# Two-layer hybrid encoder of gated delta rule and differential attention

A Trainium2 kernel in Tile, and a series of changes to it. Each change is traced through the code, then its result is given.

For each of `DEPTH` layers the kernel normalizes 256 tokens, projects them through column blocks of `w_in`, runs a bidirectional gated delta rule and eight differential-attention heads, gates both branches and adds the output projection to `xt`. Each weight tile that `weights` yields is loaded by `nc.sync`, split by ScalarE and VectorE into `hi` and `lo`, and multiplied in three matmuls that accumulate in a PSUM bank, which `evac` then reads. The delta rule writes 32-row blocks of a triangular inverse to `udr`, joins them in `merges` and applies them in `chunks`. Tile derives the semaphores from the tiles' accesses; pool tags with a few slots share SBUF, and `tc.issue_after` edges steer the order on an engine.

## The inputs

The reference program's inputs, by name, type and shape:

~~~text
x: float32 [1, 256, 1024]
positions: int32 [1, 256]
norm_w: float32 [2, 1024]
w_in: float32 [2, 1024, 10272]
conv_w: float32 [2, 5, 3072]
a_log: float32 [2, 2, 8]
dt_bias: float32 [2, 2, 8]
gdn_norm_w: float32 [2, 128]
diff_lambda: float32 [2, 4, 64]
diff_subln_w: float32 [2, 128]
w_pa: float32 [2, 1024, 1024]
w_pb: float32 [2, 1024, 1024]
w_out: float32 [2, 1024, 1024]
final_norm_w: float32 [1024]
~~~

## The kernel

This version passes the check below. Parts that the changes do not touch are left out, as marked.

~~~python
import math
from contextlib import ExitStack, nullcontext
import concourse.bass as bass
import concourse.tile as tile
from concourse import mybir
from concourse._compat import with_exitstack
F32 = mybir.dt.float32
F32R = mybir.dt.float32r
I32 = mybir.dt.int32
AF = mybir.ActivationFunctionType
ALU = mybir.AluOpType
AX = mybir.AxisListType
PSUM = bass.MemoryType.PSUM
DRAM = bass.MemoryType.DRAM
P = 128
DM = 1024
KT = DM // P
SEQ = 256
NM = SEQ // P
DEPTH = 2
NH = 8
TAPS = 5
DH = 64
RD = 8
EPS = 1e-6
HP = None
WARM = 1
BIG = -1.0e30
INV_FREQ = [
# ... lines 30 to 38 left out
TWO_PI_A = 6.28125
TWO_PI_B = 1.93500518798828125e-3
TWO_PI_C = 2.0 * math.pi - TWO_PI_A - TWO_PI_B
C_QA, C_KA, C_VA, C_AB, C_ZA = 0, 1024, 2048, 3072, 3104
C_QB, C_KB, C_VB, C_ZB, C_GA, C_GB = 4128, 5152, 6176, 7200, 8224, 9248
# ... lines 44 to 62 left out
):
    nc = tc.nc
    V, S, G, T = nc.vector, nc.scalar, nc.gpsimd, nc.tensor
    def pool(name, bufs=1, space=None):
        kw = {} if space is None else {"space": space}
        return ctx.enter_context(tc.tile_pool(name=name, bufs=bufs, **kw))
# ... lines 69 to 77 left out
    def bank(name):
        return ps_m.tile([P, 512], F32, tag="m", name=name)
    def banks2(name):
        return [ps_p.tile([P, 512], F32, tag="p", name=f"{name}{i}") for i in range(2)]
    def bank_c(name):
        return ps_c.tile([P, 512], F32, tag="c", name=name)
    def mid(ap, n):
        return ap.unsqueeze(1).to_broadcast([ap.shape[0], n] + list(ap.shape[1:]))
    def last(ap, n):
        return ap.unsqueeze(ap.ndim).to_broadcast(list(ap.shape) + [n])
    mark = {}
    ident = const.tile([P, P], F32, name="ident")
    tri = const.tile([P, 2, P], F32, name="tri")
# ... lines 91 to 93 left out
    id2 = const.tile([64, 32], F32, name="id2")
    V.tensor_tensor(id2, ident[0:64, 0:32], ident[0:64, 32:64], ALU.add)
    G.memset(tri, 1.0)
    for d, sg in ((0, 1), (1, -1)):
        G.affine_select(out=tri[:, d, :], in_=tri[:, d, :], compare_op=ALU.is_ge,
                        fill=0.0, base=0, pattern=[[sg, P]], channel_multiplier=-sg)
    mhalf = const.tile([P, 16], F32, name="mhalf")
    phalf = const.tile([P, 16], F32, name="phalf")
    G.memset(mhalf, -0.5)
    G.memset(phalf, 0.5)
    pos_i = const.tile([P, NM], I32, name="pos_i")
    with nc.allow_non_contiguous_dma(reason="one position per partition"):
        G.dma_start(out=pos_i, in_=positions.rearrange("o (m p) -> p (o m)", p=P))
    def e4(name, tag):
        return [big.tile([P, NM, 512], F32, tag=tag, name=f"{name}_{i}", bufs=2) for i in range(2)]
    def heads4(ap):
        return ap.rearrange("p (h e) -> p h e", e=P)
    def rsqrt_rows(dst, src, scale, n, power=None):
        pre = small.tile([P, 16], F32, tag="rspre", name="rspre")
        G.tensor_scalar(pre[:, :n], src, scale, EPS, ALU.mult, ALU.add)
        mark["pow"] = G.tensor_tensor(dst, pre[:, :n], (power or mhalf)[:, :n], ALU.pow).ins
    def norm_row(w_row, nm):
        row = work.tile([P, DM], F32, tag="w4c", name=f"wr_{nm}", bufs=3)
        nc.scalar.dma_start(out=row[0:1, :], in_=w_row.unsqueeze(0))
        wb = [bank(f"wb_{nm}{i}") for i in range(2)]
        for i in range(2):
            T.matmul(wb[i], tri[0:1, 0, :], row[0:1, 512 * i : 512 * i + 512], start=True, stop=True)
        return wb
    def norm_weights(w_row, nm):
        wb = work.tile([P, DM], F32, tag="w4c", name=f"wb_{nm}", bufs=3)
        nc.sync.dma_start(out=wb, in_=w_row.partition_broadcast(P))
        return [wb[:, :512], wb[:, 512:]]
    def norm_tiles(nm, m):
        return (work.tile([P, DM], F32, tag="w4c", name=f"h_{nm}{m}", bufs=3),
                small.tile([P, 1], F32, tag="xr", name=f"xr_{nm}{m}"),
                small.tile([P, 2], F32, tag="xss", name=f"xss_{nm}{m}"))
    def norm_factor(xt_, m, h, r, ss, halves_):
        for i in halves_:
            sq = S.activation(h[:, 512 * i : 512 * i + 512], xt_[i][:, m, :], AF.Square,
                              accum_out=ss[:, i : i + 1]).ins
        V.tensor_tensor(r, ss[:, 0:1], ss[:, 1:2], ALU.add)
        rsqrt_rows(r, r, 1.0 / DM, 1)
        return sq
    def normed(xt_, wb, m, nm, after=None):
        h, r, ss = norm_tiles(nm, m)
        sq = norm_factor(xt_, m, h, r, ss, range(2))
        for i in range(2):
            cs = slice(512 * i, 512 * i + 512)
            with behind(after):
                hh = V.scalar_tensor_tensor(h[:, cs], xt_[i][:, m, :], r, wb[i],
                                            ALU.mult, ALU.mult).ins
        mark["norm", m] = sq, hh
        return h
    def split_T(dst, src, m, nm, bank=bank, w=None):
        pt = bank(f"pt_{nm}{m}")
        for j in range(4):
            tr = T.transpose(pt[:, j * P : (j + 1) * P], src[:, j, :], ident).ins
        mark["turn"] = tr
        ptv = pt.rearrange("p (j t) -> p j t", j=4)
        hi = dst[:, 0, :, m * P : (m + 1) * P]
        lo = dst[:, 1, :, m * P : (m + 1) * P]
        if w is None:
            a_ = S.copy(hi, ptv).ins
            mark["split"] = a_, V.tensor_tensor(lo, ptv, hi.bitcast(F32), ALU.subtract).ins
        else:
            S.activation(hi, ptv, AF.Copy, scale=w)
            V.scalar_tensor_tensor(lo, ptv, w, hi.bitcast(F32), ALU.mult, ALU.subtract)
    def pair(nm):
        return [big.tile([P, 2, 4, SEQ], F32R, tag="p8", name=f"{nm}_{i}", bufs=4) for i in range(2)]
    def behind(ins):
        return nullcontext() if ins is None else tc.issue_after(ins)
    def weights(w, c0, n, nm, homes=(None,) * 4, ahead=True, later=None, spare=()):
        for kp in range(4):
            act, dve = (later or {}).get(kp, (None, None))
            with tc.high_priority(offset=HP) if ahead and homes[kp] is None else nullcontext():
                if homes[kp] is not None:
                    hi, lo = homes[kp][:, 0], homes[kp][:, 1]
                else:
                    hi = wpool.tile([P, 2, 512], F32R, tag="hi", name=f"hi_{nm}{kp}", bufs=2)
                    lo = wpool.tile([P, 2, 512], F32R, tag="lo", name=f"lo_{nm}{kp}", bufs=2)
                if kp in spare:
                    raw = work.tile([P, 2, 512], F32, tag="w4a", name=f"raw_{nm}{kp}", bufs=2)
                else:
                    raw = wpool.tile([P, 2, 512], F32, tag="raw", name=f"raw_{nm}{kp}", bufs=3)
                nc.sync.dma_start(
                    out=raw[:, :, :n],
                    in_=w[kp * 256 : (kp + 1) * 256, c0 : c0 + n].rearrange("(k p) c -> p k c", p=P))
                with behind(act):
                    S.copy(hi[:, :, :n], raw[:, :, :n])
                with behind(dve):
                    V.tensor_tensor(lo[:, :, :n], raw[:, :, :n], hi[:, :, :n].bitcast(F32),
                                    ALU.subtract)
            for k in range(2):
                yield 2 * kp + k, hi[:, k, :n], lo[:, k, :n]
    def proj_tm(act, w, c0, n, evac, nm, places=(None,) * 4):
        accs = banks2(f"pp_{nm}")
        for kt, hi, lo in weights(w, c0, n, nm, places):
            for m in range(NM):
                ts_ = slice(m * P, (m + 1) * P)
                o = accs[m][:, :n]
                T.matmul(o, act[kt // 4][:, 0, kt % 4, ts_], hi, start=kt == 0, stop=False)
                T.matmul(o, act[kt // 4][:, 0, kt % 4, ts_], lo, start=False, stop=False)
                mark["proj"] = T.matmul(o, act[kt // 4][:, 1, kt % 4, ts_], hi, start=False,
                                        stop=kt == KT - 1).ins
        for m in range(NM):
            evac(m, accs[m][:, :n])
    def homes(tags, nm):
        for tag, n in tags:
            t_ = big.tile([P, n, 2, 2, 512], F32R, tag=tag, name=f"w{tag}_{nm}")
            for k in range(n):
                yield t_[:, k]
    def proj_by_tile(act, w, c0, evac, nm, places, later=None, turn=None, spare=(), between=None):
        accs = banks2(f"pp_{nm}")
        ws = []
        parts = weights(w, c0, 512, nm, places, ahead=False, later=later, spare=spare)
        if between is None:
            ws.extend(parts)
        for m in range(NM):
            ts_ = slice(m * P, (m + 1) * P)
            o = accs[m]
            for kt in range(KT):
                if len(ws) == kt:
                    if kt == 2:
                        between()
                    ws.append(next(parts))
                hi, lo = ws[kt][1:]
                if kt == 6 and turn and turn(m):
                    mark["proj"] = turn(m)
                ah, al = (act[kt // 4][:, part, kt % 4, ts_] for part in range(2))
                for a_, w_ in ((ah, hi), (ah, lo), (al, hi)):
                    with behind(mark.get("proj")):
                        mark["proj"] = T.matmul(o, a_, w_, start=kt == 0 and a_ is ah and w_ is hi,
                                                stop=kt == KT - 1 and a_ is al).ins
            evac(m, o)
            yield
    def proj_fm(act, w, c0, evac, nm):
        accs = [a.rearrange("p (b t) -> p b t", b=2) for a in banks2(f"pf_{nm}")]
        for kt, hi, lo in weights(w, c0, 512, nm, later=mark.pop("later", None)):
# ... lines 232 to 245 left out
    halves = (slice(0, 64), slice(64, P))
    def silu2(dst, ps):
        S.activation(dst, ps, AF.Tanh, scale=0.5)
        V.scalar_tensor_tensor(dst, dst, 1.0, ps, ALU.add, ALU.mult)
    def srcdst(d, mm):
        return (2 * mm, 2 * mm + 1) if d == 0 else (2 * mm + 1, 2 * mm)
    U_ = big.tile([P, 2, 16, P], F32, name="U_")
# ... lines 253 to 260 left out
    for m in range(NM):
        for i in range(2):
            nc.sync.dma_start(out=xt[i][:, m, :], in_=xdr[:, i, m, :])
    def prenorm(m, xt_, wb_, l_, after=None):
        h = normed(xt_, wb_, m, f"n{l_}", after)
        for i in range(2):
            split_T(hT[i], heads4(h[:, 512 * i : 512 * i + 512]), m, f"h{l_}{i}", bank_c)
            mark["turn", m, i], mark["split", m, i] = mark["turn"], mark["split"]
    hT = pair("hT0")
    prenorm(0, xt, wb, 0)
    for l in range(DEPTH):
        lam0 = 0.8 - 0.6 * math.exp(-0.3 * l)
        wl = w_in[l]
        vb = e4(f"vb{l}", "ev")
        def evac_v(i):
            def evac(m, ps):
                S.copy(vb[i][:, m, :], ps)
            return evac
        places = list(homes((("A", 1), ("ktm", 1), ("vtm", 1), ("B", 1)), f"vb{l}"))
        later, between = {}, None
        if l == 0:
            def between():
                prenorm(1, xt, wb, 0, mark["split", 0, 1][1])
                for kp in range(1, 4):
                    later[kp] = None, mark["norm", 1][1]
        else:
            later = {2: mark["norm", 0], 3: mark["split", 0, 0]}
            mark["later"] = {0: mark["norm", 1], 1: mark["norm", 1]}
        for _ in proj_by_tile(hT, wl, C_VB, evac_v(0), f"vb{l}0", places,
                              later=later, spare=() if l else (1, 3), between=between,
                              turn=lambda m: None if m or not l else mark["turn", 1, 0]):
            pass
        if l == 0:
            norms = mark["pow"]
            with tc.issue_after(norms):
                G.memset(U_, 0.0)
            pos_f = const.tile([P, NM], F32, name="pos_f")
            with tc.issue_after(mark["norm", 1][1]):
                V.tensor_copy(pos_f, pos_i)
            freq = const.tile([P, RD], F32, name="freq")
            for i, f in enumerate(INV_FREQ):
                V.memset(freq[:, i : i + 1], f)
            ang = const.tile([P, NM, RD], F32, name="ang")
            for m in range(NM):
                V.tensor_scalar(ang[:, m, :], freq, pos_f[:, m : m + 1], None, ALU.mult)
            turns = const.tile([P, NM, RD], F32, name="turns")
            turns_i = const.tile([P, NM, RD], I32, name="turns_i")
# ... lines 308 to 312 left out
            PI_IN = 3.1415925
            V.tensor_scalar(ang, ang, PI_IN, -PI_IN, ALU.min, ALU.max)
            sin = const.tile([P, NM, RD], F32, name="sin")
            cos = const.tile([P, NM, RD], F32, name="cos")
            ang2 = const.tile([P, NM, RD], F32, name="ang2")
            over = const.tile([P, NM, RD], F32, name="over")
# ... lines 319 to 322 left out
        cw_rows = work.tile([TAPS * 24, P], F32, tag="cwr", name=f"cwr{l}", bufs=1)
# ... lines 324 to 326 left out
        cw = small.tile([P, TAPS, 24], F32, tag="cw", name=f"cw{l}")
        V.tensor_copy(cw.rearrange("p t b -> p (t b)"), cw_ps[:, : TAPS * 24])
        prm = small.tile([P, 2, 16], F32, tag="prm", name=f"prm{l}")
# ... lines 330 to 335 left out
        nega = small.tile([P, 16], F32, tag="nega", name=f"nega{l}")
        S.activation(nega, prm[:, 0, :], AF.Exp)
        V.tensor_scalar(nega, nega, -1.0, None, ALU.mult)
        nw = small.tile([P, 2], F32, tag="nw", name=f"nw{l}")
# ... lines 340 to 344 left out
        lp = work.tile([P, 4, DH], F32, tag="w2c", name=f"lp{l}", bufs=3)
# ... lines 346 to 348 left out
        lq = work.tile([P, 2, DH], F32, tag="w2c", name=f"lq{l}", bufs=3)
        for i in range(2):
            V.tensor_tensor(lq[:, i, :], lp[:, 2 * i, :], lp[:, 2 * i + 1, :], ALU.mult)
        ls = small.tile([P, 2], F32, tag="ls", name=f"ls{l}")
# ... lines 353 to 358 left out
        neglam = small.tile([P, 1], F32, tag="neglam", name=f"neglam{l}")
        V.scalar_tensor_tensor(neglam, ls[:, 1:2], -lam0, ls[:, 0:1], ALU.add, ALU.subtract)
        sqj = work.tile([P, P], F32, tag="sqj", name=f"sqj{l}", bufs=1)
        qkT = [big.tile([P, 2, 4, SEQ], F32, tag="p8", name=f"qkT{l}_{i}", bufs=4) for i in range(2)]
        def qk_part(s_, i):
                def evac_qk(m, ps):
                    st = work.tile([P, 512], F32, tag="w2a", name=f"stg{l}{s_}{i}{m}", bufs=2)
# ... lines 366 to 369 left out
                    r4 = small.tile([P, 2, 8, 2, RD], F32, tag="r4", name=f"r4{l}{s_}{i}{m}", bufs=1)
                    V.tensor_tensor(r4[:, 0], x12, both(cos), ALU.mult)
                    V.tensor_tensor(r4[:, 1], x12, both(sin), ALU.mult)
                    V.tensor_tensor(x12[:, :, 0], r4[:, 0, :, 0], r4[:, 1, :, 1], ALU.subtract)
                    V.tensor_tensor(x12[:, :, 1], r4[:, 0, :, 1], r4[:, 1, :, 0], ALU.add)
                    pt = bank(f"qkt{l}{m}{s_}{i}")
                    for b in range(4):
# ... lines 377 to 380 left out
        def vb_part(i):
            proj_tm(hT, wl, C_VB + 512 * i, 512, evac_v(i), f"vb{l}{i}")
        ab = small.tile([P, NM, 32], F32, tag="ab", name=f"ab{l}")
        wab = wpool.tile([P, 2, 512], F32, tag="raw", name=f"wab{l}", bufs=3)
        wab = wab.rearrange("p a b -> p (a b)")[:, : KT * 32].rearrange("p (k c) -> p k c", k=KT)
        nc.sync.dma_start(out=wab, in_=wl[:, C_AB : C_AB + 32].rearrange("(k p) c -> p k c", p=P))
        wabr = wpool.tile([P, 2, 512], F32R, tag="hi", name=f"wabr{l}", bufs=2)
        wabr = wabr.rearrange("p a b -> p (a b)")[:, : KT * 64].rearrange("p (k c) -> p k c", k=KT)
        S.copy(wabr[:, :, 0:32], wab)
        V.tensor_tensor(wabr[:, :, 32:64], wab, wabr[:, :, 0:32].bitcast(F32), ALU.subtract)
        abp = ps_p.tile([P, 512], F32, tag="p", name=f"abp{l}")
        for kt in range(KT):
            for part in range(2):
                T.matmul(abp[0:64, :SEQ], wabr[:, kt, :], hT[kt // 4][:, part, kt % 4, :],
                         start=kt == 0 and part == 0, stop=kt == KT - 1 and part == 1)
        abT = work.tile([64, SEQ], F32, tag="w2c", name=f"abT{l}", bufs=3)
        S.copy(abT, abp[0:64, :SEQ])
        abq = bank_c(f"abq{l}")
        for m in range(NM):
# ... lines 400 to 402 left out
        a_ = small.tile([P, NM, 32], F32, tag="ga_", name=f"ga_{l}")
        V.tensor_scalar(a_[:, :, 0:16], ab[:, :, 0:16], -1.0, None, ALU.mult)
        V.tensor_tensor(a_[:, :, 16:32], ab[:, :, 16:32], mid(prm[:, 1, :], NM), ALU.add)
        e_ = small.tile([P, NM, 40], F32, tag="ge_", name=f"ge_{l}")
        ev = e_[:, :, 0:32]
        V.scalar_tensor_tensor(ev, a_, -1.0, a_, ALU.mult, ALU.min)
        S.activation(ev, ev, AF.Exp)
        V.tensor_scalar(ev, ev, 1.0, None, ALU.add)
        kq = big.tile([P, NH, NM, 2, P], F32, tag="kq", name=f"kq{l}")
        ktm = big.tile([P, NM, NH, P], F32, tag="ktm", name=f"ktm{l}")
        vtm = big.tile([P, NM, NH, P], F32, tag="vtm", name=f"vtm{l}")
        ssk = small.tile([P, NM, NH], F32, tag="ssk", name=f"ssk{l}")
        ssq = small.tile([P, NM, NH], F32, tag="ssq", name=f"ssq{l}")
        nrm = small.tile([P, NM, NH], F32, tag="nrm", name=f"nrm{l}")
        def conv(seg, c_base, slot, g):
            def evac_conv(acc, b0):
                vf = []
                for b in range(2):
                    j4 = b0 + b
                    cb = c_base // P + 4 * g + j4
                    ca = work.tile([P, SEQ], F32, tag="conv", name=f"cv{seg}{l}{g}{j4}", bufs=2)
# ... lines 424 to 430 left out
                    th = work.tile([P, SEQ], F32, tag="vf", name=f"th{seg}{l}{g}{j4}", bufs=2)
# ... lines 432 to 459 left out
        gdr = dram.tile([NM, 8, 2, P], F32, tag="gdr", name=f"gdr{l}")
        lnc = small.tile([P, 2, NM, NH], F32, tag="lnc", name=f"lnc{l}")
        nE = small.tile([P, 4, NH], F32, tag="nE", name=f"nE{l}")
        E_ = small.tile([P, 4, NH], F32, tag="E_", name=f"E_{l}")
        def log_decays():
            kss = e_[:, :, 32:40]
            V.tensor_scalar(kss, ssk, 4.0 * EPS, None, ALU.add)
            kh = small.tile([P, NM, NH], F32, tag="kh", name=f"kh{l}")
# ... lines 468 to 475 left out
            glog = small.tile([P, NM, 16], F32, tag="glog", name=f"glog{l}")
# ... lines 477 to 483 left out
            grow = work.tile([8, 4, P], F32, tag="w2c", name=f"grow{l}", bufs=3)
# ... lines 485 to 491 left out
            ngc = small.tile([P, 4, NH], F32, tag="ngc", name=f"ngc{l}")
# ... lines 493 to 497 left out
        A = big.tile([P, 2, NM, 4, P], F32, tag="A", name=f"A{l}")
        B = big.tile([P, NM, NH, 2, P], F32, tag="B", name=f"B{l}")
        kds = small.tile([P, 2, NH], F32, tag="kds", name=f"kds{l}")
        def gram(nm, g, c, slot):
            gp = bank_c(f"{nm}{l}{g}{c}")
            for j4 in range(4):
                kqh = kq[:, 4 * g + j4, c]
                T.matmul(gp[:, j4 * P : (j4 + 1) * P], kqh[:, 0, :], kqh[:, slot, :],
                         start=True, stop=True)
            return heads4(gp)
        def decays(g, c):
# ... lines 509 to 512 left out
            end = (P - 1) * (1 - c)
            G.tensor_tensor(kds[:, c, hs4], dec[:, c, :, end], lnc[:, c, c, hs4], ALU.add)
            for d in range(2):
                sg = 1 - 2 * d
# ... lines 517 to 522 left out
        def weigh_k(g, c):
            dec = B[:, c, 4 * g : 4 * g + 4].rearrange("p h d i -> p d h i")
            dsum = work.tile([P, 4, P], F32, tag="w2c", name=f"dsum{l}{g}{c}", bufs=3)
            V.tensor_tensor(dsum, dec[:, 0], dec[:, 1], ALU.add)
            V.tensor_tensor(A[:, g, c], gram("kk", g, c, 0), dsum, ALU.mult)
        def weigh_q(g, c):
            bv = B[:, c, 4 * g : 4 * g + 4]
            V.tensor_tensor(bv, gram("kq", g, c, 1).unsqueeze(2).to_broadcast([P, 4, 2, P]), bv, ALU.mult)
        osb = lambda g, c: kq[:, 4 * g : 4 * g + 4, c, 1, :]
        adr = dram.tile([4, 16, 32, 32], F32, tag="adr", name=f"adr{l}")
        udr = dram.tile([2, 4, 2, 16, 32, 32], F32, tag="udr", name=f"udr{l}")
        la, lt, X = (work.tile([P, 32, 32], F32, tag="w4c", name=f"{nm}{l}", bufs=3) for nm in ("la", "lt", "X"))
        tmp = work.tile([P, 256], F32, tag="fstmp", name=f"fstmp{l}", bufs=1)
        def turn_blocks():
            S.activation(kds, kds, AF.Exp)
            Av = A.rearrange("p g c h i -> p (g c h) i")
            for b in range(4):
                G.dma_start(out=adr[b].rearrange("t j i -> j t i"), in_=Av[blk(b), :, blk(b)])
            adv = adr.rearrange("b t j i -> (b t) j i")
            G.dma_start(out=la[0:64], in_=adv)
            G.dma_start(out=lt[64:P], in_=adv)
            G.memset(X, 0.0)
            G.memset(X.rearrange("p c i -> p (c i)")[:, 0:1024:33], 1.0)
        def take_blocks():
            with tc.issue_after(mark["conv"]):
                V.tensor_copy(la[64:P], lt[64:P].rearrange("p j i -> p i j"))
        def substitute(j0, j1):
            for j in range(j0, j1):
                ni, nr = 31 - j, j + 1
                tv = tmp[:, : nr * ni].rearrange("p (c i) -> p c i", c=nr)
                V.tensor_tensor(tv, mid(la[:, j, j + 1 :], nr), last(X[:, :nr, j], ni), ALU.mult)
                V.tensor_tensor(X[:, :nr, j + 1 :], X[:, :nr, j + 1 :], tv, ALU.subtract)
        def spread_blocks():
            V.tensor_copy(lt, X.rearrange("p c i -> p i c"))
            for d in range(2):
                ps_ = slice(64 * d, 64 * d + 64)
                for w, src_ in enumerate((X, lt) if d == 0 else (lt, X)):
                    G.dma_start(out=udr[w, :, :, 8 * d : 8 * d + 8].rearrange("b g t j i -> (b g) (t j i)"),
                                in_=src_[ps_].rearrange("p j i -> p (j i)"))
        tix = lambda d, c, j4: (2 * d + c) * 4 + j4
        flat = lambda ap: ap.rearrange("p b e -> p (b e)")
        every = [(c, j4) for c in range(NM) for j4 in range(4)]
        def in_step(*gens):
            gens = list(gens)
            while gens:
                gens = [g_ for g_ in gens if next(g_, True) is None]
        def merges(g):
            U = U_[:, g]
            T64 = work.tile([P, 16, 64], F32, tag="w4c", name=f"T64{l}{g}", bufs=3)
            G.memset(T64[blk(0), 0:8, 32:64], 0.0)
            G.memset(T64[blk(3), 8:16, 0:32], 0.0)
            for b in range(4):
                co = 32 * (b % 2)
                G.dma_start(out=T64[blk(b), :, co : co + 32],
                            in_=udr[1, b, g].rearrange("t j i -> j t i"))
            yield
            for b in range(4 if g == 0 else 0):
                G.dma_start(out=U_[blk(b), :, :, blk(b)].rearrange("j g t i -> j (g t) i"),
                            in_=udr[0, b].rearrange("g t j i -> j (g t) i"))
            yield
            v4 = lambda ap: ap.rearrange("p (c h i) -> p c h i", c=NM, h=4)
            y64p = v4(bank_c(f"y64p{l}{g}")[:, :256])
            y64 = work.tile([P, NM, 4, 32], F32, tag="w2c", name=f"y64{l}{g}", bufs=3)
            order = [(c, j4, mm, d) for c, j4 in every for mm in range(2) for d in range(2)]
            order.sort(key=lambda k: k != (0, 0, 1, 1))
            first = mark["proj"] if g == 0 else None
            for n_, (c, j4, mm, d) in enumerate(order):
                b0, b1 = srcdst(d, mm)
                co = 32 * (b0 % 2)
                with behind(first):
                    mm_ = T.matmul(y64p[blk(b1), c, j4, :], A[blk(b0), g, c, j4, blk(b1)],
                                   T64[blk(b0), tix(d, c, j4), co : co + 32], start=True, stop=True)
                if n_ == 0:
                    first = mm_.ins
            S.copy(y64, y64p)
            yield
            zt64 = v4(bank_c(f"zt64{l}{g}")[:, :256])
# ... lines 600 to 622 left out
            y128 = work.tile([P, NM, 4, 64], F32, tag="w2c", name=f"y128{l}{g}", bufs=3)
# ... lines 624 to 640 left out
        def chunks(g):
            U = U_[:, g]
            h0 = 4 * g
            hs4 = slice(h0, h0 + 4)
            def four(nm, lhs, rhs):
                ps = bank_c(f"{nm}{l}{g}")
                for j4 in range(4):
                    T.matmul(ps[:, j4 * P : (j4 + 1) * P], lhs(j4), rhs(j4), start=True, stop=True)
                return ps
            y1 = [A[:, g, d] for d in range(2)]
            st = [ktm[:, d, hs4, :] for d in range(2)]
            y2 = [vtm[:, 1 - d, hs4, :] for d in range(2)]
            for d in range(2):
                ps = four(f"y1p{d}", lambda j: U[:, tix(d, d, j), :], lambda j: vtm[:, d, h0 + j, :])
                S.copy(flat(y1[d]), ps)
            yield
            for d in range(2):
                G.tensor_tensor(st[d], st[d], last(kds[:, d, hs4], P), ALU.mult)
                ps = four(f"sp{d}", lambda j: st[d][:, j, :], lambda j: y1[d][:, j, :])
                S.copy(flat(st[d]), ps)
            yield
            for d in range(2):
                cs = 1 - d
                ps = four(f"ks{d}", lambda j: kq[:, h0 + j, cs, 0, :], lambda j: st[d][:, j, :])
                for j4 in range(4):
                    V.scalar_tensor_tensor(y2[d][:, j4, :], ps[:, j4 * P : (j4 + 1) * P],
                                           nE[:, 2 * d + cs, h0 + j4 : h0 + j4 + 1],
                                           y2[d][:, j4, :], ALU.mult, ALU.add)
            yield
            for d in range(2):
                cs = 1 - d
                ps = four(f"y2p{d}", lambda j: U[:, tix(d, cs, j), :], lambda j: y2[d][:, j, :])
                S.copy(flat(y2[d]), ps)
                ps = four(f"qs{d}", lambda j: kq[:, h0 + j, cs, 1, :], lambda j: st[d][:, j, :])
                for j4 in range(4):
                    S.activation(osb(g, cs)[:, j4, :], ps[:, j4 * P : (j4 + 1) * P], AF.Copy,
                                 scale=E_[:, 2 * d + cs, h0 + j4 : h0 + j4 + 1])
            yield
            for c in range(NM):
                po = bank_c(f"po{l}{g}{c}")
                for j4 in range(4):
                    for d in range(2):
                        yy = y1[d] if d == c else y2[d]
                        T.matmul(po[:, j4 * P : (j4 + 1) * P], B[:, c, h0 + j4, d, :], yy[:, j4, :],
                                 start=d == 0, stop=d == 1)
                V.tensor_tensor(osb(g, c), heads4(po), osb(g, c), ALU.add)
            yield
        s_all = small.tile([P, NH, 2, NM], F32, tag="s_all", name=f"s_all{l}")
        ssb = small.tile([P, NM, NH], F32, tag="ssb", name=f"ssb{l}")
        ob = e4(f"ob{l}", "eo")
        def head(h):
            es = work.tile([P, 2, NM, SEQ], F32, tag="w4a", name=f"es{l}{h}", bufs=2)
            mx = small.tile([P, 2, NM], F32, tag="mx", name=f"mx{l}{h}")
            sp = banks2(f"sc{l}{h}")
            for qt in range(NM):
                for n in (1, 0):
                    rows = slice(64 * n, 64 * n + 64)
                    with nullcontext() if n else tc.high_priority(offset=HP):
                        mm = T.matmul(sp[n][:, qt * SEQ : (qt + 1) * SEQ],
                                      qkT[h // 4][rows, 0, h % 4, qt * P : (qt + 1) * P],
                                      qkT[h // 4][rows, 1, h % 4, :], start=True, stop=True)
                    if qt or not n:
                        tc.keep_in_program_order(mm)
            for n in range(2):
                spv = sp[n].rearrange("p (q k) -> p q k", q=NM)
                V.tensor_reduce(mx[:, n, :], spv, AX.X, ALU.max, negate=True)
                for qt in range(NM):
                    S.activation(es[:, n, qt, :], spv[:, qt, :], AF.Exp, bias=mx[:, n, qt : qt + 1],
                                 accum_out=s_all[:, h, n, qt : qt + 1])
            cc = small.tile([P, NM], F32, tag="cc", name=f"cc{l}{h}")
            V.reciprocal(cc, s_all[:, h, 1, :])
            V.scalar_tensor_tensor(cc, s_all[:, h, 0, :], neglam, cc, ALU.mult, ALU.mult)
            ap_ = bank(f"at{l}{h}")
            aT = work.tile([P, NM, SEQ], F32, tag="w2a", name=f"aT{l}{h}", bufs=2)
            for qt in range(NM):
                V.scalar_tensor_tensor(es[:, 0, qt, :], es[:, 1, qt, :], cc[:, qt : qt + 1],
                                       es[:, 0, qt, :], ALU.mult, ALU.add)
                for kt in range(NM):
                    T.transpose(ap_[:, kt * SEQ + qt * P : kt * SEQ + (qt + 1) * P],
                                es[:, 0, qt, kt * P : (kt + 1) * P], ident)
            S.copy(aT.rearrange("p k q -> p (k q)"), ap_)
            op_ = bank(f"av{l}{h}")
            for qt in range(NM):
                for kt in range(NM):
                    T.matmul(op_[:, qt * P : (qt + 1) * P], aT[:, kt, qt * P : (qt + 1) * P],
                             vb[h // 4][:, kt, h % 4 * P : h % 4 * P + P], start=kt == 0, stop=kt == NM - 1)
            oh = ob[h // 4][:, :, h % 4 * P : h % 4 * P + P]
            S.copy(oh, op_[:, :SEQ].rearrange("p (q e) -> p q e", q=NM))
            for qt in range(NM):
                S.activation(sqj[:, :P], oh[:, qt, :], AF.Square, accum_out=ssb[:, qt, h : h + 1])
        zb = e4(f"zb{l}", "ex")
        za = [work.tile([P, NM, 512], F32, tag="w4c", name=f"za{l}_{i}", bufs=3) for i in range(2)]
        def z_part(z, c_base, nm, i):
            def evac_z(m, ps):
                silu2(z[i][:, m, :], ps)
            proj_tm(hT, wl, c_base + 512 * i, 512, evac_z, f"{nm}{l}{i}")
        conv("k", C_KA, 0, 0)
        conv("k", C_KA, 0, 1)
# ... lines 739 to 763 left out
        qk_part(1, 1)
        head(0)
        z_part(zb, C_ZB, "zb", 0)
        head(1)
        z_part(zb, C_ZB, "zb", 1)
        head(2)
        head(3)
        z_part(za, C_ZA, "za", 0)
        in_step(merges(0), merges(1))
        head(4)
        head(5)
        in_step(chunks(0), chunks(1))
        z_part(za, C_ZA, "za", 1)
        head(6)
        head(7)
        r0 = small.tile([P, NM, NH], F32, tag="r0", name=f"r0{l}")
        V.reciprocal(r0, s_all[:, :, 0, :].rearrange("p h q -> p q h"))
        rb = small.tile([P, NM, NH], F32, tag="rb", name=f"rb{l}")
        V.tensor_tensor(ssb, ssb, r0, ALU.mult)
        V.tensor_tensor(ssb, ssb, r0, ALU.mult)
        rsqrt_rows(rb.rearrange("p q h -> p (q h)"), ssb.rearrange("p q h -> p (q h)"), 1.0 / P, 16)
        V.scalar_tensor_tensor(rb, rb, 0.5 * (1.0 - lam0), r0, ALU.mult, ALU.mult)
        def gated(o_, z_, r_, nw_, yT, nm):
            for i in range(2):
                for m in range(NM):
                    zv, ov = heads4(z_[i][:, m, :]), o_(i, m)
                    for j in range(4):
                        V.scalar_tensor_tensor(ov[:, j, :], ov[:, j, :],
                                               r_[:, m, 4 * i + j : 4 * i + j + 1],
                                               zv[:, j, :], ALU.mult, ALU.mult)
                    split_T(yT[i], ov, m, f"{nm}{i}", w=nw_)
        ybT = pair(f"ybT{l}")
        gated(lambda i, m: heads4(ob[i][:, m, :]), zb, rb, nw[:, 1:2], ybT, f"yb{l}")
        def gate(c_base, nm, tag):
            gt = e4(nm, tag)
            for i in range(2):
                def evac_g(m, ps, i=i):
                    S.activation(gt[i][:, m, :], ps, AF.Tanh, scale=0.5)
                proj_tm(hT, wl, c_base + 512 * i, 512, evac_g, f"{nm}{i}")
            return gt
        def branch(yT, w_, gt, nm):
            for i in range(2):
                def evac_p(m, ps, i=i):
                    gs = gt[i][:, m, :]
                    V.scalar_tensor_tensor(gs, gs, 1.0, ps, ALU.add, ALU.mult)
                proj_tm(yT, w_, 512 * i, 512, evac_p, f"{nm}{i}")
        gtb = gate(C_GB, f"gb{l}", "ev")
        branch(ybT, w_pb[l], gtb, f"pb{l}")
        gta = gate(C_GA, f"ga{l}", "eo")
        rq2 = small.tile([P, NM, NH], F32, tag="rq2", name=f"rq2{l}")
        rq = small.tile([P, NM, NH], F32, tag="rq", name=f"rq{l}")
        V.tensor_scalar(rq2, ssq, 0.25 * P, EPS * P, ALU.mult, ALU.add)
        G.tensor_tensor(rq.rearrange("p c h -> p (c h)"), rq2.rearrange("p c h -> p (c h)"),
                        mhalf, ALU.pow)
        V.tensor_tensor(rq2, rq, rq, ALU.mult)
        sso = small.tile([P, NM, NH], F32, tag="sso", name=f"sso{l}")
        for m in range(NM):
            for h in range(NH):
                S.activation(sqj[:, :P], osb(h // 4, m)[:, h % 4, :], AF.Square,
                             accum_out=sso[:, m, h : h + 1])
        V.tensor_tensor(sso, sso, rq2, ALU.mult)
        ro = small.tile([P, NM, NH], F32, tag="ro", name=f"ro{l}")
        rsqrt_rows(ro.rearrange("p c h -> p (c h)"), sso.rearrange("p c h -> p (c h)"), 1.0 / P, 16)
        V.scalar_tensor_tensor(ro, ro, 0.5, rq, ALU.mult, ALU.mult)
        yaT = pair(f"yaT{l}")
        gated(osb, za, ro, nw[:, 0:1], yaT, f"ya{l}")
        branch(yaT, w_pa[l], gta, f"pa{l}")
        mT = pair(f"mT{l}")
        for i in range(2):
            for m in range(NM):
                V.tensor_tensor(gta[i][:, m, :], gta[i][:, m, :], gtb[i][:, m, :], ALU.add)
                split_T(mT[i], heads4(gta[i][:, m, :]), m, f"mg{l}{i}")
        xt = e4(f"xt{l + 1}", "ex")
        for i in range(2):
            nc.sync.dma_start(out=xt[i], in_=xdr[:, i])
        def evac_o(i):
            def evac(m, ps):
                xs = xt[i][:, m, :]
                V.scalar_tensor_tensor(xs, ps, 0.5, xs, ALU.mult, ALU.add)
            return evac
        proj_tm(mT, w_out[l], 0, 512, evac_o(0), f"o{l}0",
                [None, None] + list(homes((("ktm", 1), ("vtm", 1)), f"o{l}0")))
        more = l + 1 < DEPTH
        wb = norm_weights(norm_w[l + 1] if more else final_norm_w, f"n{l + 1}")
        o_last = proj_by_tile(mT, w_out[l], 512, evac_o(1), f"o{l}1",
                              list(homes((("kq", 2), ("B", 2)), f"o{l}1")),
                              turn=lambda m: mark["turn", 0, 0] if m and more else None)
        outs = []
        for m in range(NM if not more else 0):
            outs.append(norm_tiles("nf", m))
            h, r, ss = outs[m]
            S.activation(h[:, 512:], xt[0][:, m, :], AF.Square, accum_out=ss[:, 0:1])
            V.tensor_tensor(h[:, :512], xt[0][:, m, :], wb[0], ALU.mult)
        if more:
            hT = pair(f"hT{l + 1}")
            xdr = dram.tile([P, 2, NM, 512], F32, tag="xdr", name=f"xdr{l}")
        for m, _ in enumerate(o_last):
            if more:
                prenorm(m, xt, wb, l + 1)
            else:
                h, r, ss = outs[m]
                hv = h.rearrange("p (i d) -> p i d", i=2)
                norm_factor(xt, m, h, r, ss, (1,))
                S.activation(hv[:, 0], hv[:, 0], AF.Copy, scale=r)
                V.scalar_tensor_tensor(hv[:, 1], xt[1][:, m, :], r, wb[1], ALU.mult, ALU.mult)
                for i in range(2):
                    nc.sync.dma_start(out=out[0, m * P : (m + 1) * P, 512 * i : 512 * i + 512],
                                      in_=hv[:, i])
        if more:
# ... lines 873 to 875 left out
_INS = ["x", "positions", "norm_w", "w_in", "conv_w", "a_log", "dt_bias", "gdn_norm_w",
        "diff_lambda", "diff_subln_w", "w_pa", "w_pb", "w_out", "final_norm_w"]
def kernel(**inputs):
# ... lines 879 to 883 left out
    for name in _INS:
        a = _np.ascontiguousarray(inputs[name])
        arrays[f"in_{name}_dram"] = a
        args.append(nc.dram_tensor(f"in_{name}_dram", a.shape, mybir.dt.from_np(a.dtype),
                                   kind="ExternalInput").ap())
    args.append(nc.dram_tensor("out_0_dram", (1, SEQ, DM), F32, kind="ExternalOutput").ap())
# ... lines 890 to 894 left out
~~~

## The check

Each version is built for the chip and then run in the instruction-level simulator with its race detector on. The run must end, and the outputs must be finite and agree with the reference within bounds. A version can fail by a data race (a PSUM bank conflict among them), a semaphore race, a deadlock, NaN or inf, wrong values, a read of memory that it has not written, or a refusal by the build. The simulator fills memory that was never written with NaN and refuses most reads of bytes that still belong to an earlier tile. Tile gives a tile its slot at its first write; tiles of one tag take their slots in the order in which the code first writes them, while other ready work may be reordered; a deadlock over slots is found when the kernel is built.

## Change 1, to the kernel above

~~~diff
--- before.py
+++ after.py
@@ -131,7 +131,7 @@
         for i in halves_:
             sq = S.activation(h[:, 512 * i : 512 * i + 512], xt_[i][:, m, :], AF.Square,
                               accum_out=ss[:, i : i + 1]).ins
-        V.tensor_tensor(r, ss[:, 0:1], ss[:, 1:2], ALU.add)
+        G.tensor_tensor(r, ss[:, 0:1], ss[:, 1:2], ALU.add)
         rsqrt_rows(r, r, 1.0 / DM, 1)
         return sq
     def normed(xt_, wb, m, nm, after=None):
@@ -573,11 +573,11 @@
             G.memset(T64[blk(3), 8:16, 0:32], 0.0)
             for b in range(4):
                 co = 32 * (b % 2)
-                G.dma_start(out=T64[blk(b), :, co : co + 32],
+                (nc.sync if g else G).dma_start(out=T64[blk(b), :, co : co + 32],
                             in_=udr[1, b, g].rearrange("t j i -> j t i"))
             yield
             for b in range(4 if g == 0 else 0):
-                G.dma_start(out=U_[blk(b), :, :, blk(b)].rearrange("j g t i -> j (g t) i"),
+                nc.sync.dma_start(out=U_[blk(b), :, :, blk(b)].rearrange("j g t i -> j (g t) i"),
                             in_=udr[0, b].rearrange("g t j i -> j (g t) i"))
             yield
             v4 = lambda ap: ap.rearrange("p (c h i) -> p c h i", c=NM, h=4)
@@ -839,14 +839,14 @@
         def evac_o(i):
             def evac(m, ps):
                 xs = xt[i][:, m, :]
-                V.scalar_tensor_tensor(xs, ps, 0.5, xs, ALU.mult, ALU.add)
+                mark["evac_o", i, m] = V.scalar_tensor_tensor(xs, ps, 0.5, xs, ALU.mult, ALU.add).ins
             return evac
         proj_tm(mT, w_out[l], 0, 512, evac_o(0), f"o{l}0",
                 [None, None] + list(homes((("ktm", 1), ("vtm", 1)), f"o{l}0")))
         more = l + 1 < DEPTH
         wb = norm_weights(norm_w[l + 1] if more else final_norm_w, f"n{l + 1}")
         o_last = proj_by_tile(mT, w_out[l], 512, evac_o(1), f"o{l}1",
-                              list(homes((("kq", 2), ("B", 2)), f"o{l}1")),
+                              list(homes((("kq", 2), ("B", 2)), f"o{l}1")), spare=(1, 3),
                               turn=lambda m: mark["turn", 0, 0] if m and more else None)
         outs = []
         for m in range(NM if not more else 0):
~~~

The change moves the row-sum add in `norm_factor` to GpSimd, issues the `U_` loads and one group's `T64` loads from `nc.sync`, records `evac_o`, and places two raw tiles of the last projection in `w4a`. Two things are to be checked: whether the `nc.sync` loads of `T64` and `U_` follow the `udr` writes without blocking loads those writes need, and whether both `w4a` raw tiles obtain slots.

`spread_blocks` writes `udr` with `G.dma_start` from `X` and `lt`. VectorE made those from blocks that `turn_blocks` moved through `adr`, also with `G.dma_start`, so none of the moves of these blocks between `adr` and `udr` uses `nc.sync`. `udr` is a tile of the `dram` pool, so each load of `T64` or `U_` waits for the writers' completion semaphores, the ordering that the Trainium skill (DMA: Bandwidth & Descriptors) gives for dependent DMAs. The weight loads behind `A` and behind `mark["conv"]`, which the copy in `take_blocks` follows, are predecessors of the `udr` writes, so they stand ahead of these loads in any schedule. A wait on `nc.sync` therefore blocks nothing that it needs.

Tag `w4a` has two slots. Its writers run in code order: after the raw tiles of layer 0's first projection, the `es` tiles up to heads 6 and 7, then the raw tiles of `kp` 1 and 3, then the next layer's `es`. An `es` tile ends with the transposes in `head`. The raw tiles end with splits into homes under `kq` and `B`, freed by `gated(osb, ...)` and by `chunks`. Neither takes a `w4a` tile, so both raw tiles get slots. The moved add touches only `ss` and `r`, in SBUF.

Verdict: it passes the check.

Result: the version passed the check.

## Change 2, on top of change 1

~~~diff
--- before.py
+++ after.py
@@ -188,6 +188,25 @@
     def proj_tm(act, w, c0, n, evac, nm, places=(None,) * 4):
         accs = banks2(f"pp_{nm}")
         for kt, hi, lo in weights(w, c0, n, nm, places):
+            if nm[:2] in ("zb", "gb"):
+                for part, w_ in ((0, hi), (0, lo), (1, hi)):
+                    for m, r in ((0, 0), (1, 1), (1, 0), (0, 1)):
+                        rows = halves[r]
+                        mark["proj"] = T.matmul(
+                            accs[m][:, :n], act[kt // 4][rows, part, kt % 4, m * P : (m + 1) * P], w_[rows],
+                            start=kt == 0 and part == 0 and w_ is hi and m == r,
+                            stop=kt == KT - 1 and part == 1 and m != r).ins
+                continue
+            if nm[:2] == "--":
+                for m in range(NM):
+                    for part, w_ in ((0, hi), (0, lo), (1, hi)):
+                        for cols in halves:
+                            mark["proj"] = T.matmul(
+                                accs[m][cols, :n],
+                                act[kt // 4][:, part, kt % 4, m * P + cols.start : m * P + cols.stop], w_,
+                                start=kt == 0 and part == 0 and w_ is hi,
+                                stop=kt == KT - 1 and part == 1).ins
+                continue
             for m in range(NM):
                 ts_ = slice(m * P, (m + 1) * P)
                 o = accs[m][:, :n]
@@ -284,10 +303,11 @@
                 for kp in range(1, 4):
                     later[kp] = None, mark["norm", 1][1]
         else:
-            later = {2: mark["norm", 0], 3: mark["split", 0, 0]}
+            later = {0: (None, mark["evac_o", 1, 0]), 1: (mark["norm", 0][0], mark["norm", 0][1]),
+                     2: mark["norm", 0], 3: mark["split", 0, 0]}
             mark["later"] = {0: mark["norm", 1], 1: mark["norm", 1]}
         for _ in proj_by_tile(hT, wl, C_VB, evac_v(0), f"vb{l}0", places,
-                              later=later, spare=() if l else (1, 3), between=between,
+                              later=later, spare=(1, 3), between=between,
                               turn=lambda m: None if m or not l else mark["turn", 1, 0]):
             pass
         if l == 0:
@@ -386,8 +406,11 @@
         nc.sync.dma_start(out=wab, in_=wl[:, C_AB : C_AB + 32].rearrange("(k p) c -> p k c", p=P))
         wabr = wpool.tile([P, 2, 512], F32R, tag="hi", name=f"wabr{l}", bufs=2)
         wabr = wabr.rearrange("p a b -> p (a b)")[:, : KT * 64].rearrange("p (k c) -> p k c", k=KT)
-        S.copy(wabr[:, :, 0:32], wab)
-        V.tensor_tensor(wabr[:, :, 32:64], wab, wabr[:, :, 0:32].bitcast(F32), ALU.subtract)
+        late = mark["norm", 1] if l else (None, None)
+        with behind(late[0]):
+            S.copy(wabr[:, :, 0:32], wab)
+        with behind(late[1]):
+            V.tensor_tensor(wabr[:, :, 32:64], wab, wabr[:, :, 0:32].bitcast(F32), ALU.subtract)
         abp = ps_p.tile([P, 512], F32, tag="p", name=f"abp{l}")
         for kt in range(KT):
             for part in range(2):
~~~

The change splits the `zb` and `gb` projections into 64-row matmuls, gives layer 1's first projection two `w4a` raw tiles and further ordering edges, and orders the `wabr` split behind the norm. Two things are to be checked: whether each `accs` bank is cleared once and then receives both row halves without overlapping writes, and whether the edges in `later` and `late` form no cycle with slot waits.

For `zb` and `gb` each step runs (m, r) as (0, 0), (1, 1), (1, 0), (0, 1). `start` needs `m == r`, so `accs[0]` is cleared by (0, 0) and `accs[1]` by (1, 1), once each and first in its bank. But `rows = halves[r]` places the operands at partitions 0 or 64, which are two row tiles of the array. Both (0, 0) and (0, 1) write all of `accs[0][:, :n]`: 128 partitions by 512 columns, one bank.

Nothing stands between those two but matmuls into `accs[1]`; both are PE instructions and no semaphore separates them. The Trainium skill (TensorE: Matmul & The Clock Gate) has different row tiles run concurrently, and its page PSUM — Partial Sum Buffer forbids two row tiles to access one bank at once and leaves the ordering to software. So in the first `zb` projection the two writes to `accs[0]` race; `accs[1]` is paired the same way, and `gb` comes later.

The new edges in `later` and `late` point only to instructions of layer 0's end, which need no layer 1 slot, so they close no cycle.

Verdict: it fails with a data race.

Result: the version failed with a data race.

~~~text
PsumBankConflict: PSUM bank conflict (core 0): PE WRITE(pp_zb000_2147) and the earlier PE WRITE(pp_zb000_2147) both use PSUM bank 2, partitions 0-31, and nothing orders them: the earlier instruction is PE instruction #1013 and engine PE is only synchronized with PE instructions through #1006. PSUM collision: two Tensor Engine matmuls from different row tiles (stationary operands at SBUF partitions 0 and 64, tiling mode 64x128) write the same PSUM bank quadrant (partitions 0-127 and 0-127) without ordering. The PE array runs different row tiles of one tiling mode concurrently; on trn2 this is NRT error 1004 (PSUM_COLLISION) at 4 or more fp32 columns per matmul and silently wrong sums at 1-2 columns. Order the two with a semaphore wait, or put them on different banks. (neuron-cc's scheduler fences such pairs, in a pass concourse does not run; Tile serializes the accesses to each PSUM bank.)
[cut]
~~~

## Change 3, to the kernel above

~~~diff
--- before.py
+++ after.py
@@ -113,18 +113,18 @@
         G.tensor_scalar(pre[:, :n], src, scale, EPS, ALU.mult, ALU.add)
         mark["pow"] = G.tensor_tensor(dst, pre[:, :n], (power or mhalf)[:, :n], ALU.pow).ins
     def norm_row(w_row, nm):
-        row = work.tile([P, DM], F32, tag="w4c", name=f"wr_{nm}", bufs=3)
+        row = work.tile([P, DM], F32, tag="w4c", name=f"wr_{nm}", bufs=4)
         nc.scalar.dma_start(out=row[0:1, :], in_=w_row.unsqueeze(0))
         wb = [bank(f"wb_{nm}{i}") for i in range(2)]
         for i in range(2):
             T.matmul(wb[i], tri[0:1, 0, :], row[0:1, 512 * i : 512 * i + 512], start=True, stop=True)
         return wb
     def norm_weights(w_row, nm):
-        wb = work.tile([P, DM], F32, tag="w4c", name=f"wb_{nm}", bufs=3)
+        wb = work.tile([P, DM], F32, tag="w4c", name=f"wb_{nm}", bufs=4)
         nc.sync.dma_start(out=wb, in_=w_row.partition_broadcast(P))
         return [wb[:, :512], wb[:, 512:]]
     def norm_tiles(nm, m):
-        return (work.tile([P, DM], F32, tag="w4c", name=f"h_{nm}{m}", bufs=3),
+        return (work.tile([P, DM], F32, tag="w4c", name=f"h_{nm}{m}", bufs=4),
                 small.tile([P, 1], F32, tag="xr", name=f"xr_{nm}{m}"),
                 small.tile([P, 2], F32, tag="xss", name=f"xss_{nm}{m}"))
     def norm_factor(xt_, m, h, r, ss, halves_):
@@ -386,8 +386,11 @@
         nc.sync.dma_start(out=wab, in_=wl[:, C_AB : C_AB + 32].rearrange("(k p) c -> p k c", p=P))
         wabr = wpool.tile([P, 2, 512], F32R, tag="hi", name=f"wabr{l}", bufs=2)
         wabr = wabr.rearrange("p a b -> p (a b)")[:, : KT * 64].rearrange("p (k c) -> p k c", k=KT)
-        S.copy(wabr[:, :, 0:32], wab)
-        V.tensor_tensor(wabr[:, :, 32:64], wab, wabr[:, :, 0:32].bitcast(F32), ALU.subtract)
+        late = mark["norm", 1] if l else (None, None)
+        with behind(late[0]):
+            S.copy(wabr[:, :, 0:32], wab)
+        with behind(late[1]):
+            V.tensor_tensor(wabr[:, :, 32:64], wab, wabr[:, :, 0:32].bitcast(F32), ALU.subtract)
         abp = ps_p.tile([P, 512], F32, tag="p", name=f"abp{l}")
         for kt in range(KT):
             for part in range(2):
@@ -531,7 +534,7 @@
         osb = lambda g, c: kq[:, 4 * g : 4 * g + 4, c, 1, :]
         adr = dram.tile([4, 16, 32, 32], F32, tag="adr", name=f"adr{l}")
         udr = dram.tile([2, 4, 2, 16, 32, 32], F32, tag="udr", name=f"udr{l}")
-        la, lt, X = (work.tile([P, 32, 32], F32, tag="w4c", name=f"{nm}{l}", bufs=3) for nm in ("la", "lt", "X"))
+        la, lt, X = (work.tile([P, 32, 32], F32, tag="w4c", name=f"{nm}{l}", bufs=4) for nm in ("la", "lt", "X"))
         tmp = work.tile([P, 256], F32, tag="fstmp", name=f"fstmp{l}", bufs=1)
         def turn_blocks():
             S.activation(kds, kds, AF.Exp)
@@ -568,7 +571,7 @@
                 gens = [g_ for g_ in gens if next(g_, True) is None]
         def merges(g):
             U = U_[:, g]
-            T64 = work.tile([P, 16, 64], F32, tag="w4c", name=f"T64{l}{g}", bufs=3)
+            T64 = work.tile([P, 16, 64], F32, tag="w4c", name=f"T64{l}{g}", bufs=4)
             G.memset(T64[blk(0), 0:8, 32:64], 0.0)
             G.memset(T64[blk(3), 8:16, 0:32], 0.0)
             for b in range(4):
@@ -729,7 +732,7 @@
             for qt in range(NM):
                 S.activation(sqj[:, :P], oh[:, qt, :], AF.Square, accum_out=ssb[:, qt, h : h + 1])
         zb = e4(f"zb{l}", "ex")
-        za = [work.tile([P, NM, 512], F32, tag="w4c", name=f"za{l}_{i}", bufs=3) for i in range(2)]
+        za = [work.tile([P, NM, 512], F32, tag="w4c", name=f"za{l}_{i}", bufs=4) for i in range(2)]
         def z_part(z, c_base, nm, i):
             def evac_z(m, ps):
                 silu2(z[i][:, m, :], ps)
@@ -769,13 +772,13 @@
         head(2)
         head(3)
         z_part(za, C_ZA, "za", 0)
-        in_step(merges(0), merges(1))
         head(4)
         head(5)
-        in_step(chunks(0), chunks(1))
         z_part(za, C_ZA, "za", 1)
+        in_step(merges(0), merges(1))
         head(6)
         head(7)
+        in_step(chunks(0), chunks(1))
         r0 = small.tile([P, NM, NH], F32, tag="r0", name=f"r0{l}")
         V.reciprocal(r0, s_all[:, :, 0, :].rearrange("p h q -> p q h"))
         rb = small.tile([P, NM, NH], F32, tag="rb", name=f"rb{l}")
@@ -809,7 +812,6 @@
                 proj_tm(yT, w_, 512 * i, 512, evac_p, f"{nm}{i}")
         gtb = gate(C_GB, f"gb{l}", "ev")
         branch(ybT, w_pb[l], gtb, f"pb{l}")
-        gta = gate(C_GA, f"ga{l}", "eo")
         rq2 = small.tile([P, NM, NH], F32, tag="rq2", name=f"rq2{l}")
         rq = small.tile([P, NM, NH], F32, tag="rq", name=f"rq{l}")
         V.tensor_scalar(rq2, ssq, 0.25 * P, EPS * P, ALU.mult, ALU.add)
@@ -825,8 +827,10 @@
         ro = small.tile([P, NM, NH], F32, tag="ro", name=f"ro{l}")
         rsqrt_rows(ro.rearrange("p c h -> p (c h)"), sso.rearrange("p c h -> p (c h)"), 1.0 / P, 16)
         V.scalar_tensor_tensor(ro, ro, 0.5, rq, ALU.mult, ALU.mult)
-        yaT = pair(f"yaT{l}")
+        yaT = big.tile([P, 2, 2, 4, SEQ], F32R, tag="B", name=f"yaT{l}")
+        yaT = [yaT[:, i] for i in range(2)]
         gated(osb, za, ro, nw[:, 0:1], yaT, f"ya{l}")
+        gta = gate(C_GA, f"ga{l}", "eo")
         branch(yaT, w_pa[l], gta, f"pa{l}")
         mT = pair(f"mT{l}")
         for i in range(2):
@@ -839,14 +843,14 @@
         def evac_o(i):
             def evac(m, ps):
                 xs = xt[i][:, m, :]
-                V.scalar_tensor_tensor(xs, ps, 0.5, xs, ALU.mult, ALU.add)
+                mark["evac_o", i, m] = V.scalar_tensor_tensor(xs, ps, 0.5, xs, ALU.mult, ALU.add).ins
             return evac
         proj_tm(mT, w_out[l], 0, 512, evac_o(0), f"o{l}0",
                 [None, None] + list(homes((("ktm", 1), ("vtm", 1)), f"o{l}0")))
         more = l + 1 < DEPTH
         wb = norm_weights(norm_w[l + 1] if more else final_norm_w, f"n{l + 1}")
         o_last = proj_by_tile(mT, w_out[l], 512, evac_o(1), f"o{l}1",
-                              list(homes((("kq", 2), ("B", 2)), f"o{l}1")),
+                              list(homes((("kq", 2), ("B", 2)), f"o{l}1")), spare=(1, 3),
                               turn=lambda m: mark["turn", 0, 0] if m and more else None)
         outs = []
         for m in range(NM if not more else 0):
~~~

The change gives `w4c` four slots, moves `merges` and `chunks` later, places `yaT` under tag `B`, computes `gta` after it, and adds ordering edges and `w4a` raw tiles. Two things are to be checked: whether `yaT` takes the `B` slot only after `chunks` has read the decays, and whether four `w4c` slots serve both `za` tiles and both `T64` tiles.

`yaT` is now one tile of tag `B`, 4096 words per partition like `B` itself. Its first write is the `S.activation` of `split_T` inside `gated(osb, za, ...)`, whose input comes from `osb`. The last write of `osb` before `gated` is `V.tensor_tensor(osb(g, c), heads4(po), osb(g, c), ALU.add)` in `chunks`, and `po` comes from matmuls that read `B[:, c, h0 + j4, d, :]`. The decays are thus read before `yaT` is written, and the slot's release waits for those reads too. The later `gta` keeps `hT` alive in `p8`, where `hT` and `ybT` fill the four slots; `mT` follows once `branch(ybT, ...)` has read `ybT`.

All six lines of tag `w4c` say `bufs=4`. First writes run `la`, `lt`, `X`, the two `za` tiles, the two `T64` tiles, then `wb`. `la` ends with `substitute`; `lt` and `X` end with the `udr` writes, which the `T64` loads need anyway. The `za` tiles last until `gated`, and `T64` is local to `merges`, so the peak is 2 + 2 = 4 slots.

Verdict: it passes the check.

Result: the version passed the check.

## Change 4, on top of change 3

~~~diff
--- before.py
+++ after.py
@@ -113,18 +113,18 @@
         G.tensor_scalar(pre[:, :n], src, scale, EPS, ALU.mult, ALU.add)
         mark["pow"] = G.tensor_tensor(dst, pre[:, :n], (power or mhalf)[:, :n], ALU.pow).ins
     def norm_row(w_row, nm):
-        row = work.tile([P, DM], F32, tag="w4c", name=f"wr_{nm}", bufs=4)
+        row = work.tile([P, DM], F32, tag="w4c", name=f"wr_{nm}", bufs=3)
         nc.scalar.dma_start(out=row[0:1, :], in_=w_row.unsqueeze(0))
         wb = [bank(f"wb_{nm}{i}") for i in range(2)]
         for i in range(2):
             T.matmul(wb[i], tri[0:1, 0, :], row[0:1, 512 * i : 512 * i + 512], start=True, stop=True)
         return wb
     def norm_weights(w_row, nm):
-        wb = work.tile([P, DM], F32, tag="w4c", name=f"wb_{nm}", bufs=4)
+        wb = work.tile([P, DM], F32, tag="w4c", name=f"wb_{nm}", bufs=3)
         nc.sync.dma_start(out=wb, in_=w_row.partition_broadcast(P))
         return [wb[:, :512], wb[:, 512:]]
     def norm_tiles(nm, m):
-        return (work.tile([P, DM], F32, tag="w4c", name=f"h_{nm}{m}", bufs=4),
+        return (work.tile([P, DM], F32, tag="w4c", name=f"h_{nm}{m}", bufs=3),
                 small.tile([P, 1], F32, tag="xr", name=f"xr_{nm}{m}"),
                 small.tile([P, 2], F32, tag="xss", name=f"xss_{nm}{m}"))
     def norm_factor(xt_, m, h, r, ss, halves_):
@@ -284,10 +284,11 @@
                 for kp in range(1, 4):
                     later[kp] = None, mark["norm", 1][1]
         else:
-            later = {2: mark["norm", 0], 3: mark["split", 0, 0]}
+            later = {0: (None, mark["evac_o", 1, 0]), 1: (mark["norm", 0][0], mark["norm", 0][1]),
+                     2: mark["norm", 0], 3: mark["split", 0, 0]}
             mark["later"] = {0: mark["norm", 1], 1: mark["norm", 1]}
         for _ in proj_by_tile(hT, wl, C_VB, evac_v(0), f"vb{l}0", places,
-                              later=later, spare=() if l else (1, 3), between=between,
+                              later=later, spare=(1, 3), between=between,
                               turn=lambda m: None if m or not l else mark["turn", 1, 0]):
             pass
         if l == 0:
@@ -534,7 +535,7 @@
         osb = lambda g, c: kq[:, 4 * g : 4 * g + 4, c, 1, :]
         adr = dram.tile([4, 16, 32, 32], F32, tag="adr", name=f"adr{l}")
         udr = dram.tile([2, 4, 2, 16, 32, 32], F32, tag="udr", name=f"udr{l}")
-        la, lt, X = (work.tile([P, 32, 32], F32, tag="w4c", name=f"{nm}{l}", bufs=4) for nm in ("la", "lt", "X"))
+        la, lt, X = (work.tile([P, 32, 32], F32, tag="w4c", name=f"{nm}{l}", bufs=3) for nm in ("la", "lt", "X"))
         tmp = work.tile([P, 256], F32, tag="fstmp", name=f"fstmp{l}", bufs=1)
         def turn_blocks():
             S.activation(kds, kds, AF.Exp)
@@ -571,7 +572,7 @@
                 gens = [g_ for g_ in gens if next(g_, True) is None]
         def merges(g):
             U = U_[:, g]
-            T64 = work.tile([P, 16, 64], F32, tag="w4c", name=f"T64{l}{g}", bufs=4)
+            T64 = work.tile([P, 16, 64], F32, tag="w4c", name=f"T64{l}{g}", bufs=3)
             G.memset(T64[blk(0), 0:8, 32:64], 0.0)
             G.memset(T64[blk(3), 8:16, 0:32], 0.0)
             for b in range(4):
@@ -732,7 +733,7 @@
             for qt in range(NM):
                 S.activation(sqj[:, :P], oh[:, qt, :], AF.Square, accum_out=ssb[:, qt, h : h + 1])
         zb = e4(f"zb{l}", "ex")
-        za = [work.tile([P, NM, 512], F32, tag="w4c", name=f"za{l}_{i}", bufs=4) for i in range(2)]
+        za = [work.tile([P, NM, 512], F32, tag="w4c", name=f"za{l}_{i}", bufs=3) for i in range(2)]
         def z_part(z, c_base, nm, i):
             def evac_z(m, ps):
                 silu2(z[i][:, m, :], ps)
@@ -774,8 +775,8 @@
         z_part(za, C_ZA, "za", 0)
         head(4)
         head(5)
+        in_step(merges(0), merges(1))
         z_part(za, C_ZA, "za", 1)
-        in_step(merges(0), merges(1))
         head(6)
         head(7)
         in_step(chunks(0), chunks(1))
@@ -812,6 +813,7 @@
                 proj_tm(yT, w_, 512 * i, 512, evac_p, f"{nm}{i}")
         gtb = gate(C_GB, f"gb{l}", "ev")
         branch(ybT, w_pb[l], gtb, f"pb{l}")
+        gta = gate(C_GA, f"ga{l}", "eo")
         rq2 = small.tile([P, NM, NH], F32, tag="rq2", name=f"rq2{l}")
         rq = small.tile([P, NM, NH], F32, tag="rq", name=f"rq{l}")
         V.tensor_scalar(rq2, ssq, 0.25 * P, EPS * P, ALU.mult, ALU.add)
@@ -830,7 +832,6 @@
         yaT = big.tile([P, 2, 2, 4, SEQ], F32R, tag="B", name=f"yaT{l}")
         yaT = [yaT[:, i] for i in range(2)]
         gated(osb, za, ro, nw[:, 0:1], yaT, f"ya{l}")
-        gta = gate(C_GA, f"ga{l}", "eo")
         branch(yaT, w_pa[l], gta, f"pa{l}")
         mT = pair(f"mT{l}")
         for i in range(2):
~~~

The change returns `w4c` to three slots, runs `merges` before the second `za` part, computes `gta` before `yaT`, and extends layer 1's `later` and `spare`. Two things are to be checked: whether each `T64` and `za` tile finds a `w4c` slot in first-write order, and whether layer 1's `w4a` raw tiles are freed by splits that the `later` edges allow to run.

All six lines of tag `w4c` say `bufs=3` again. After `la`, `lt` and `X` the first writes run: the first `za` tile, `T64` of group 0, `T64` of group 1, the second `za` tile, then `wb`. `la` ends with `substitute`, and `lt` and `X` with the `udr` writes, so three slots come free for the first three. `T64` is local to `merges`, whose banks are of tag `c`. The second `za` tile is written by the evacuation of the last `z_part`, from tag `p`, so its wait for a `T64` slot holds up no bank that `merges` uses, and the readers that free the slot are scheduled ahead of that write. The slot left over goes to `wb`, and the `za` slots end with `gated`.

In `w4a` the order is the output projection's raw tiles of `kp` 1 and 3, layer 1's raw tiles of `kp` 1 and 3, then layer 1's `es`. The first pair is split once `kq` and `B` are free, after `gated` and `branch(yaT, ...)`. Layer 1's splits follow `mark["norm", 0]` and `mark["split", 0, 0]`, set in the `prenorm` that closes layer 0. That code needs none of layer 1's raw tiles, so every wait points backwards.

Verdict: it passes the check.

Result: the version passed the check.

## Change 5, on top of change 4

~~~diff
--- before.py
+++ after.py
@@ -131,7 +131,7 @@
         for i in halves_:
             sq = S.activation(h[:, 512 * i : 512 * i + 512], xt_[i][:, m, :], AF.Square,
                               accum_out=ss[:, i : i + 1]).ins
-        V.tensor_tensor(r, ss[:, 0:1], ss[:, 1:2], ALU.add)
+        G.tensor_tensor(r, ss[:, 0:1], ss[:, 1:2], ALU.add)
         rsqrt_rows(r, r, 1.0 / DM, 1)
         return sq
     def normed(xt_, wb, m, nm, after=None):
@@ -186,8 +186,20 @@
             for k in range(2):
                 yield 2 * kp + k, hi[:, k, :n], lo[:, k, :n]
     def proj_tm(act, w, c0, n, evac, nm, places=(None,) * 4):
+        by_rows = nm[:2] in ("zb", "gb")
         accs = banks2(f"pp_{nm}")
+        if by_rows:
+            accs += banks2(f"pr_{nm}")
         for kt, hi, lo in weights(w, c0, n, nm, places):
+            if by_rows:
+                for part, w_ in ((0, hi), (0, lo), (1, hi)):
+                    for m in range(NM):
+                        for r, rows in enumerate(halves):
+                            mark["proj"] = T.matmul(
+                                accs[2 * r + m][:, :n], act[kt // 4][rows, part, kt % 4, m * P : (m + 1) * P],
+                                w_[rows], start=kt == 0 and part == 0 and w_ is hi,
+                                stop=kt == KT - 1 and part == 1).ins
+                continue
             for m in range(NM):
                 ts_ = slice(m * P, (m + 1) * P)
                 o = accs[m][:, :n]
@@ -577,11 +589,11 @@
             G.memset(T64[blk(3), 8:16, 0:32], 0.0)
             for b in range(4):
                 co = 32 * (b % 2)
-                G.dma_start(out=T64[blk(b), :, co : co + 32],
+                (nc.sync if g else G).dma_start(out=T64[blk(b), :, co : co + 32],
                             in_=udr[1, b, g].rearrange("t j i -> j t i"))
             yield
             for b in range(4 if g == 0 else 0):
-                G.dma_start(out=U_[blk(b), :, :, blk(b)].rearrange("j g t i -> j (g t) i"),
+                nc.sync.dma_start(out=U_[blk(b), :, :, blk(b)].rearrange("j g t i -> j (g t) i"),
                             in_=udr[0, b].rearrange("g t j i -> j (g t) i"))
             yield
             v4 = lambda ap: ap.rearrange("p (c h i) -> p c h i", c=NM, h=4)
@@ -773,13 +785,13 @@
         head(2)
         head(3)
         z_part(za, C_ZA, "za", 0)
+        in_step(merges(0), merges(1))
         head(4)
         head(5)
-        in_step(merges(0), merges(1))
+        in_step(chunks(0), chunks(1))
         z_part(za, C_ZA, "za", 1)
         head(6)
         head(7)
-        in_step(chunks(0), chunks(1))
         r0 = small.tile([P, NM, NH], F32, tag="r0", name=f"r0{l}")
         V.reciprocal(r0, s_all[:, :, 0, :].rearrange("p h q -> p q h"))
         rb = small.tile([P, NM, NH], F32, tag="rb", name=f"rb{l}")
@@ -829,8 +841,7 @@
         ro = small.tile([P, NM, NH], F32, tag="ro", name=f"ro{l}")
         rsqrt_rows(ro.rearrange("p c h -> p (c h)"), sso.rearrange("p c h -> p (c h)"), 1.0 / P, 16)
         V.scalar_tensor_tensor(ro, ro, 0.5, rq, ALU.mult, ALU.mult)
-        yaT = big.tile([P, 2, 2, 4, SEQ], F32R, tag="B", name=f"yaT{l}")
-        yaT = [yaT[:, i] for i in range(2)]
+        yaT = pair(f"yaT{l}")
         gated(osb, za, ro, nw[:, 0:1], yaT, f"ya{l}")
         branch(yaT, w_pa[l], gta, f"pa{l}")
         mT = pair(f"mT{l}")
~~~

The change splits the `zb` and `gb` projections by row halves into four accumulators, moves an add to GpSimd and some loads to `nc.sync`, runs `merges` and `chunks` earlier, and returns `yaT` to `pair`. Two things are to be checked: whether tag `p` can hold four accumulators open at once, and whether what `evac` reads for each `m` includes both row halves.

With `by_rows`, `accs` holds four tiles of tag `p`, each `[P, 512]` in F32, which is one 2 KiB bank; four of PSUM's eight banks are open together. Matmuls write `accs[2 * r + m]`, so rows 0 to 63 go to `accs[0]` and `accs[1]`, and rows 64 to 127 to `accs[2]` and `accs[3]`. Two row tiles therefore never share a bank, and each bank gets 8 × 3 = 24 matmuls with one `start` and one `stop`. The tag's slot count is set in a line left out: with fewer than four slots the build would find a deadlock, and with four or more what follows holds.

The closing loop is unchanged: `for m in range(NM):` calls `evac(m, accs[m][:, :n])`, with `NM` equal to 2. It reads `accs[0]` and `accs[1]` only. No line reads `accs[2]` or `accs[3]`, and no matmul adds them to the other pair.

Each result is thus a sum over 64 of every 128 contraction rows, 512 of 1024. `silu2` turns that half into `zb`, and the Tanh in `evac_g` turns it into `gtb`. Both scale the attention branch for every token and column, so the output has finite but wrong values.

Verdict: it gives wrong values.

Result: the version gave wrong values.

~~~text
output 0 (1, 256, 1024): relative error 7.869e-01 (under 2e-2 is asked for); farthest at (0, 110, 925): -6.7258405685424805 for 3.995831251144409
~~~
